# A change to a kernel

A Trainium2 kernel in raw Bass. Each change is traced through the code before it is run; then its result is given, and at the end why.

## The inputs

From the reference program:

~~~python
D_MODEL = 2048
BATCH = 1
SEQ = 256
DEPTH = 1
HEAD_DIM = 128
N_HEAD_SLOTS = 8
DILATED_GROUPS = ((128, 1), (512, 4), (2048, 16))
N_GROUPS = len(DILATED_GROUPS)
ATTN_WIDTH = N_HEAD_SLOTS * HEAD_DIM
POOL_WINDOWS = (2, 4, 8, 16)
N_POOL_GROUPS = len(POOL_WINDOWS)
POOL_WIDTH = D_MODEL // 2
POOL_GROUP = POOL_WIDTH // N_POOL_GROUPS
N_BRANCHES = 2
SPLIT_SIZES = (N_GROUPS * ATTN_WIDTH,
               N_GROUPS * ATTN_WIDTH,
               N_GROUPS * ATTN_WIDTH,
               ATTN_WIDTH,
               POOL_WIDTH,
               POOL_WIDTH,
               N_BRANCHES * D_MODEL)
IN_WIDTH = sum(SPLIT_SIZES)
DEEPNORM_ALPHA = (2.0 * DEPTH) ** 0.25
DEEPNORM_BETA = (8.0 * DEPTH) ** -0.25
LN_EPS = 1e-5
NEG_INF = -1e30
kernel_name = "hybrid_dilated_attn_pool_gated_deepnorm"
_drawn_inputs = setup_inputs
def setup_inputs(seed: int = 0) -> dict:
    key = jax.random.key(seed)
    ks = jax.random.split(key, 11)
    f32 = jnp.float32
    x = jax.random.normal(ks[0], (BATCH, SEQ, D_MODEL), f32)
    w_in = jax.random.normal(ks[1], (DEPTH, D_MODEL, IN_WIDTH), f32) * D_MODEL ** -0.5
    b_gate = jax.random.normal(ks[2], (DEPTH, N_BRANCHES * D_MODEL), f32) * 0.02
    w_pool = jax.random.normal(ks[3], (DEPTH, N_POOL_GROUPS, POOL_GROUP, POOL_GROUP), f32) * POOL_GROUP ** -0.5
    pool_scale = 1.0 + 0.02 * jax.random.normal(ks[4], (DEPTH, POOL_WIDTH), f32)
    w_proj_attn = jax.random.normal(ks[5], (DEPTH, ATTN_WIDTH, D_MODEL), f32) * ATTN_WIDTH ** -0.5 * DEEPNORM_BETA
    w_proj_pool = jax.random.normal(ks[6], (DEPTH, POOL_WIDTH, D_MODEL), f32) * POOL_WIDTH ** -0.5 * DEEPNORM_BETA
    w_out = jax.random.normal(ks[7], (DEPTH, D_MODEL, D_MODEL), f32) * D_MODEL ** -0.5 * DEEPNORM_BETA
    ln_gamma = 1.0 + 0.02 * jax.random.normal(ks[8], (DEPTH, D_MODEL), f32)
    ln_beta = 0.02 * jax.random.normal(ks[9], (DEPTH, D_MODEL), f32)
    return {"x": x, "w_in": w_in, "b_gate": b_gate, "w_pool": w_pool, "pool_scale": pool_scale,
            "w_proj_attn": w_proj_attn, "w_proj_pool": w_proj_pool, "w_out": w_out,
            "ln_gamma": ln_gamma, "ln_beta": ln_beta}
def setup_inputs(seed=0):
    import zlib
    import numpy as np
    out = dict(_drawn_inputs(seed))
    spreads = {}
    factors = {'b_gate': 8.0,
     'pool_scale': 8.0,
     'w_proj_attn': 3.109,
     'ln_gamma': 2.862,
     'ln_beta': 2.783}
    for name, (base, spread) in spreads.items():
        noise = np.random.default_rng([zlib.crc32(name.encode()), seed]).standard_normal(out[name].shape)
        drawn = base * np.exp(spread * noise) if base else spread * noise
        out[name] = __import__('jax').numpy.asarray(drawn.astype(out[name].dtype))
    for name, factor in factors.items():
        out[name] = (out[name] * factor).astype(out[name].dtype)
    return out
~~~

## The kernel

This version passes the check below. Parts that the changes do not touch are left out, as marked.

~~~python
from contextlib import ExitStack
import numpy as np
import concourse.bass as bass
from concourse import mybir
F32 = mybir.dt.float32
F32R = mybir.dt.float32r
ALU = mybir.AluOpType
ACT = mybir.ActivationFunctionType
P = 128
SEQ = 256
D_MODEL = 2048
HEADS = 8
HEAD_DIM = 128
DILATED = ((128, 1), (512, 4), (2048, 16))
GROUPS = len(DILATED)
POOL_WINDOWS = (2, 4, 8, 16)
POOL_GROUP = 256
POOL_WIDTH = D_MODEL // 2
POOL_TILES = POOL_WIDTH // P
POOL_STEPS = 4
POOL_COEFS = POOL_STEPS + 1
LN_EPS = 1e-5
ALPHA = 2.0 ** 0.25
SCALE = HEAD_DIM ** -0.5
NEG_INF = -1e30
TT = SEQ // P
KT = D_MODEL // P
OT = D_MODEL // P
HALF = KT // 2
CHUNK = KT * P
RING = 3
AHEAD = 2
WARM_UP = 17
A_STEPS, A_CHUNKS = HEADS, 12
B_STEPS, B_CHUNKS = 4, 12
A_BANKED = A_CHUNKS - GROUPS - 1
POOL_MAP = A_STEPS * A_CHUNKS
B_FIRST = POOL_MAP + 1
C_FIRST = B_FIRST + B_STEPS * B_CHUNKS
CHUNKS = C_FIRST + OT
BLOCK = 512
ROWS = 5
BLOCKS = D_MODEL // BLOCK
BLOCK_CHUNKS = OT // BLOCKS
BLOCK_KT = KT // BLOCK_CHUNKS
FROM = 1
V_FIRST, Z_ATTN, U_POOL, Z_POOL = 6, 9, 10, 11
SCORES_AFTER, SOFTMAX_SUM, PT_AFTER, PT_SPLIT = 6, 7, 8, 9
assert V_FIRST % RING == 0 and GROUPS == RING
S0 = GROUPS * P
THIRD = 512 + GROUPS * SEQ
S1 = GROUPS * SEQ
PTW = SEQ + P
PAD = 16
def banked(j):
    return j - min(max(j - V_FIRST, 0), GROUPS) - int(j > U_POOL)
def layer_kernel(nc, xt_d, x_d, stream_d, bias_d, scale_d, gamma_d, rows_d, row_kind_d, ident_d, mask_d,
                 coef_d, inv_d, out_d):
    with ExitStack() as ctx:
        def sem(name):
            return ctx.enter_context(nc.semaphore(name))
        def psum(name, shape):
            return ctx.enter_context(nc.psum_tensor(name, shape, F32))
        arena = ctx.enter_context(nc.sbuf_tensor("arena", [P, 206 * 256], F32))
# ... lines 65 to 67 left out
        def place(at, items):
            made = []
            for name, shape, dt in items:
                made.append(nc.alloc_sbuf_tensor_at(name, [P] + shape, dt, offset=at))
                at += 4 * int(np.prod(shape))
            return at, made
# ... lines 74 to 105 left out
        _, (xt_raw,) = place(at_phase, [("xt_raw", [KT, SEQ], F32)])
        _, (zeros,) = place(at_ya, [("zeros", [512], F32R)])
        end_b, (yp, merged) = place(at_phase, [
            ("yp", [POOL_TILES, 2, SEQ], F32R), ("merged", [OT, 2, SEQ], F32R)])
        _, (yp_f,) = place(end_b - 2 * 2 * SEQ * 4, [("yp_f", [2, 2 * SEQ], F32)])
        _, (res,) = place(at_p, [("res", [TT, D_MODEL], F32)])
        _, (gamma, rows) = place(at_ya, [("gamma", [D_MODEL], F32), ("rows", [D_MODEL], F32)])
        _, (rows_hi, rows_signed) = place(at_phase, [
            ("rows_hi", [D_MODEL], F32), ("rows_signed", [D_MODEL], F32)])
        _, (shift_rows, row_parts) = place(at_szp, [
            ("shift_rows", [TT, P], F32R), ("row_parts", [D_MODEL], F32R)])
        assert max(end_a, end_b) <= nc.sbuf_usable_end, (end_a, end_b, nc.sbuf_usable_end)
        proj_ps = psum("proj_ps", [P, 2, 512])
# ... lines 119 to 123 left out
        def block_sum(c, t):
            return (value_ps, mixed_ps)[t] if c % 2 == 0 else attn_ps[:, (2 + t) * 512:(3 + t) * 512]
        def norm_shift(t, c):
            if t == 0:
                return attn_ps[:, c * 512:(c + 1) * 512] if c < 2 else proj_ps[:, c - 2, :]
            return block_sum(c // 2, c % 2)
        x_landed = [sem(f"x_landed{q}") for q in range(4)]
        consts_landed = sem("consts_landed")
        tail_landed = sem("tail_landed")
        first_half_landed = [sem(f"first_half_landed{n}") for n in range(2)]
        raw_landed = [sem(f"raw_landed{s}") for s in range(RING)]
        zeros_ready = sem("zeros_ready")
        x_hi_done = sem("x_hi_done")
        x_lo_done = sem("x_lo_done")
        hi_split = sem("hi_split")
        lo_split = sem("lo_split")
        chunk_done = sem("chunk_done")
        act_evac = sem("act_evac")
# ... lines 142 to 176 left out
        N_CONSTS = 6
        CONSTS = 16 * N_CONSTS
        block = ctx.enter_context(nc.Block())
        def landed(eng, n, j, i, per):
            eng.wait_ge(raw_landed[(n + j) % RING], 16 * ((n + j) // RING + 1) + i * (16 * per // RING))
        @block.sync
        def _(sp):
            def load(slot, chunk):
                sp.dma_start(w_raw[:, slot, :], stream_d[chunk, :, :]).then_inc(raw_landed[slot], 16)
            def load_x(q):
                sp.dma_start(xt_raw[:, 4 * q:4 * q + 4, :], xt_d[q, :, :, :]).then_inc(x_landed[q], 16)
            def load_half(n, half):
                cols = slice(half * HALF * P, (half + 1) * HALF * P)
                sp.dma_start(w_raw[:, n, cols], stream_d[n, :, cols]).then_inc(
                    (first_half_landed[n], raw_landed[n])[half], 16)
            load_x(0)
            load_half(0, 0)
            load_x(1)
            load_half(0, 1)
            load_x(2)
            load_x(3)
            load_half(1, 0)
            load_half(1, 1)
            load(2, 2)
            for dst, src in ((ident[:, :], ident_d), (coef[:, :], coef_d), (gate_bias[:, :], bias_d),
                             (pool_scale[:, :], scale_d), (mask[:, :], mask_d), (inv[:, :, :], inv_d)):
                sp.dma_start(dst, src).then_inc(consts_landed, 16)
            whole = (CHUNKS - RING) // RING
            with sp.Fori(0, whole) as i:
                for j in range(RING):
                    sp.wait_ge(lo_split, i * (2 * RING) + 2 * (j + 1))
                    sp.dma_start(w_raw[:, j, :],
                                 stream_d[bass.ds(i * RING + (RING + j), 1), :, :]
                                 .rearrange("a p n -> (a p) n")).then_inc(raw_landed[j], 16)
            for n in range(RING * (whole + 1), CHUNKS):
                sp.wait_ge(lo_split, 2 * (n - RING + 1))
                load(n % RING, n)
            for n in range(TT * BLOCKS):
                sp.wait_ge(out_ready, n + 1)
                t, cols = n // BLOCKS, slice(n % BLOCKS * BLOCK, (n % BLOCKS + 1) * BLOCK)
                sp.dma_start(out_d[t, :, cols], res[:, t, cols]).then_inc(out_landed, 16)
            sp.wait_ge(out_landed, 16 * TT * BLOCKS)
        @block.tensor
        def _(pe):
            mm, turn = nc.tensor.matmul, nc.tensor.transpose
            ring_hi = w_hi[:, :, :].rearrange("p r c -> p (r c)")
            ring_lo = w_lo[:, :, :].rearrange("p r c -> p (r c)")
            def product(out, a_hi, a_lo, b_hi, b_lo, first=True, last=True):
                mm(out, a_hi, b_hi, start=first, stop=False)
                mm(out, a_hi, b_lo, start=False, stop=False)
                return mm(out, a_lo, b_hi, start=False, stop=last)
            def chunk(n, j, i, per, moving, between=None):
                slot = (n + j) % RING
                for half in range(2):
                    pe.wait_ge(lo_split, 2 * (n + j) + half + 1 + i * (2 * per))
                    for k in range(half * HALF, (half + 1) * HALF):
                        if between:
                            between(k)
                        bank, tile, first, last = moving(k)
                        cols = slice(k * P, (k + 1) * P)
                        done = product(bank, w_hi[:, slot, cols], w_lo[:, slot, cols],
                                       tile[:, 0, :], tile[:, 1, :], first, last)
                done.then_inc(chunk_done, 1)
            def next_bank(j, i):
                pe.wait_ge(proj_free, FROM + banked(j) + i * A_BANKED)
                if j == Z_POOL:
                    pe.wait_ge(u_copied, i + 1)
            def from_x(bank):
                return lambda k: (proj_ps[:, bank, 0:SEQ], xt[:, k, :, :], k == 0, k == KT - 1)
            def x_arrives(k):
                if k % 4 == 0:
                    pe.wait_ge(x_lo_done, k // 4 + 1)
            def scores(i):
                pe.wait_ge(proj_free, FROM + V_FIRST + i * A_BANKED)
                pe.wait_ge(pt_split, FROM + i * GROUPS)
                q = slice(0, P)
                for g in range(GROUPS):
                    out = (attn_ps[:, 0:512] if g < 2 else attn_ps[:, THIRD:THIRD + 2 * P]).rearrange(
                        "p (a c) -> p a c", a=2)
                    cols = slice(g * P, (g + 1) * P) if g < 2 else q
                    mm(out[:, :, cols], q_hi[:, g, q], keys[:, g, :, 0:P], start=True, stop=False)
                    mm(out[:, 1, cols], q_lo[:, g, q], keys[:, g, 0, 0:P], start=False, stop=True)
                q = slice(P, SEQ)
                for g in range(GROUPS):
                    at = 512 + g * SEQ
                    done = product(attn_ps[:, at:at + SEQ], q_hi[:, g, q], q_lo[:, g, q],
                                   keys[:, g, 0, :], keys[:, g, 1, :])
                done.then_inc(scores_ready, 1)
            def turn_probs(i):
                pe.wait_ge(consts_landed, CONSTS)
                pe.wait_ge(probs_ready, i * 2 + 2)
                for g in range(GROUPS):
                    at = g * 512
                    turn(attn_ps[:, at:at + P], s_sb[:, g * P:(g + 1) * P], ident[:, :])
                    for kt in range(2):
                        src = S0 + g * SEQ + kt * P
                        done = turn(attn_ps[:, at + P + kt * P:at + 2 * P + kt * P],
                                    s_sb[:, src:src + P], ident[:, :])
                    done.then_inc(pt_ready, 1)
            def values(j, i):
                n = V_FIRST + j
                pe.wait_ge(lo_split, 2 * n + 2 + i * (2 * A_CHUNKS))
                if j == 0:
                    pe.wait_ge(v_split, FROM + i * TT)
                before, upto = j * KT // GROUPS, (j + 1) * KT // GROUPS
                for k in range(before, upto):
                    cols = slice(k * GROUPS * P, (k + 1) * GROUPS * P)
                    for t in range(TT):
                        tokens = slice(t * P, (t + 1) * P)
                        done = product(v_ps[t][:, :], xt[:, k, 0, tokens], xt[:, k, 1, tokens],
                                       ring_hi[:, cols], ring_lo[:, cols], k == 0, k == KT - 1)
                    if j > 0 and k == before:
                        done.then_inc(chunk_done, 1)
                if j == GROUPS - 1:
                    done.then_inc(chunk_done, 1)
            def mix(i):
                pe.wait_ge(pt_split, FROM + i * GROUPS + GROUPS)
                pe.wait_ge(v_split, FROM + i * TT + TT)
                pe.wait_ge(mixed_free, FROM + i)
                for g in range(GROUPS):
                    v = slice(g * P, (g + 1) * P)
                    for kt in range(TT):
                        queries, cols = ((slice(0, SEQ), slice(0, SEQ)), (slice(P, SEQ), slice(SEQ, PTW)))[kt]
                        done = product(mixed_ps[:, queries], v_hi[:, kt, v], v_lo[:, kt, v],
                                       pt[:, g, 0, cols], pt[:, g, 1, cols],
                                       g == 0 and kt == 0, g == GROUPS - 1 and kt == TT - 1)
                done.then_inc(mixed_ready, 1)
            pe.wait_ge(zeros_ready, 1)
            for _ in range(WARM_UP):
                mm(mixed_ps[:, :], zeros[:, 0:P], zeros[:, :], start=True, stop=True)
            pe.sem_inc(chunk_done, FROM)
            with pe.Fori(0, A_STEPS) as i:
                for j in range(A_CHUNKS):
                    if V_FIRST <= j < V_FIRST + GROUPS:
                        values(j - V_FIRST, i)
                    else:
                        chunk(0, j, i, A_CHUNKS, from_x(j % 2), x_arrives if j == 0 else None)
                    next_bank(j, i)
                    if j == SCORES_AFTER:
                        scores(i)
                    if j == PT_AFTER:
                        turn_probs(i)
                mix(i)
            pe.wait_ge(lo_split, 2 * POOL_MAP + 2)
            pe.wait_ge(pool_split, POOL_TILES)
            slot = POOL_MAP % RING
            for g in range(POOL_TILES // 2):
                for m in range(2):
                    for kk in range(2):
                        cols = slice((g * 2 + kk) * POOL_GROUP + m * P, (g * 2 + kk) * POOL_GROUP + (m + 1) * P)
                        last = product(attn_ps[:, g * 512 + m * SEQ:g * 512 + (m + 1) * SEQ],
                                       w_hi[:, slot, cols], w_lo[:, slot, cols],
                                       p_hi[:, 2 * g + kk, :], p_lo[:, 2 * g + kk, :],
                                       first=(kk == 0), last=(kk == 1))
                last.then_inc(pool_ready if g < POOL_TILES // 2 - 1 else chunk_done, 1)
            pe.wait_ge(proj_free, FROM + A_STEPS * A_BANKED)
            def from_y(k):
                bank, kk = k // HALF, k % HALF
                return (proj_pair[:, bank, :], (ya, yp)[bank][:, kk, :, :],
                        kk == 0, kk == HALF - 1)
            with pe.Fori(0, B_STEPS) as i:
                for j in range(B_CHUNKS):
                    d, z = j // 3, j % 3
                    if z < 2:
                        pe.wait_ge(tanh_done, 2 * A_STEPS + 2 * (d - 1) + z + 1 + i * (2 * B_STEPS))
                        chunk(B_FIRST, j, i, B_CHUNKS, from_x(z))
                    else:
# ... lines 344 to 347 left out
            def out_products(n, kk, t):
                c, k = (n - C_FIRST) // BLOCK_CHUNKS, (n - C_FIRST) % BLOCK_CHUNKS * BLOCK_KT + kk
                cols, tokens = slice(kk * BLOCK, (kk + 1) * BLOCK), slice(t * P, (t + 1) * P)
                if k == 0 and c >= 2:
                    pe.wait_ge(rows_added, TT * (c - 2) + t + 1)
                return product(block_sum(c, t)[:, :], merged[:, k, 0, tokens], merged[:, k, 1, tokens],
                               w_hi[:, n % RING, cols], w_lo[:, n % RING, cols], k == 0, k == KT - 1)
# ... lines 355 to 365 left out
            for t in range(TT):
                for kk in range(BLOCK_KT):
                    done = out_products(CHUNKS - 1, kk, t)
                done.then_inc((first_rows_done, chunk_done)[t], 1)
            def turn_row(t):
                pe.wait_ge(shift_ready, t + 1)
                turn((value_ps, mixed_ps)[t][0:ROWS, 0:P], shift_parts[:, t, 0:ROWS],
                     ident[:, :]).then_inc(row_turned, 1)
            def shift_product(t, c):
                mm(norm_shift(t, c)[:, :], shift_rows[0:ROWS, t, :], row_parts[0:ROWS, c * BLOCK:(c + 1) * BLOCK],
                   start=True, stop=True).then_inc(norm_shift_ready, 1)
            turn_row(0)
            pe.wait_ge(rows_split, 1)
# ... lines 379 to 386 left out
        @block.scalar
        def _(act):
            activation = nc.scalar.activation
            def hi_part(slot, half):
                cols = slice(half * HALF * P, (half + 1) * HALF * P)
                activation(w_hi[:, slot, cols], w_raw[:, slot, cols], ACT.Copy).then_inc(hi_split, 1)
            def split_hi(n, j, i, per):
                landed(act, n, j, i, per)
                if n or j >= RING or per:
                    act.wait_ge(chunk_done, FROM + n + j - AHEAD + i * per)
                for half in range(2):
                    hi_part((n + j) % RING, half)
            def projected(n, j, i, per):
                act.wait_ge(chunk_done, FROM + n + j + 1 + i * per)
            for q in range(4):
                act.wait_ge(x_landed[q], 16)
                activation(xt[:, 4 * q:4 * q + 4, 0, :], xt_raw[:, 4 * q:4 * q + 4, :],
                           ACT.Copy).then_inc(x_hi_done, 1)
                if q < 2:
                    act.wait_ge((first_half_landed[0], raw_landed[0])[q], 16)
                    hi_part(0, q)
            for half in range(2):
                act.wait_ge((first_half_landed[1], raw_landed[1])[half], 16)
                hi_part(1, half)
            def exp_probs(i):
                act.wait_ge(max_ready, i + 1)
                for t, cols in ((0, slice(0, S0)), (1, slice(S0, S0 + S1))):
                    activation(s_sb[:, cols], s_sb[:, cols], ACT.Exp, bias=nmax[:, t:t + 1], scale=SCALE,
                               accum_out=den[:, t:t + 1]).then_inc(exp_done, 1)
            def v_hi_parts(i):
                act.wait_ge(chunk_done, FROM + V_FIRST + GROUPS + i * A_CHUNKS)
                for t in range(TT):
                    activation(v_hi[:, t, :], v_ps[t][:, :], ACT.Copy).then_inc(v_hi_done, 1)
            with act.Fori(0, A_STEPS) as i:
                for j in range(A_CHUNKS):
                    if j == SOFTMAX_SUM:
                        exp_probs(i)
                    if j == PT_SPLIT:
                        for g in range(GROUPS):
                            act.wait_ge(pt_ready, i * GROUPS + g + 1)
                            activation(pt[:, g, 0, :], attn_ps[:, g * 512:g * 512 + PTW],
                                       ACT.Copy).then_inc(pt_hi_done, 1)
                    split_hi(0, j + AHEAD, i, A_CHUNKS)
                    if j == V_FIRST + GROUPS - 1:
                        v_hi_parts(i)
                    if j < V_FIRST:
                        projected(0, j, i, A_CHUNKS)
                        activation((q_hi[:, j // 2, :], keys[:, j // 2, 0, :])[j % 2],
                                   proj_ps[:, j % 2, 0:SEQ], ACT.Copy).then_inc(act_evac, 1)
                    if j in (Z_ATTN, Z_POOL):
                        projected(0, j, i, A_CHUNKS)
                        activation(th_gate[:, int(j == Z_POOL), :], proj_ps[:, j % 2, 0:SEQ], ACT.Tanh,
                                   scale=0.5).then_inc(tanh_done, 1)
                    if j == U_POOL:
                        projected(0, j, i, A_CHUNKS)
                        activation(u_pad[:, PAD:PAD + SEQ], proj_ps[:, j % 2, 0:SEQ],
                                   ACT.Copy).then_inc(u_copied, 1)
            split_hi(POOL_MAP, AHEAD, 0, 0)
            act.wait_ge(chunk_done, FROM + POOL_MAP + 1)
            act.dma_start(res[:, :, :], x_d).then_inc(tail_landed, 16)
            for g in range(POOL_TILES // 2):
                act.wait_ge(yp_f_ready, 2 * g + 2)
                activation(yp[:, 2 * g:2 * g + 2, 0, :],
                           yp_f[:, g % 2, :].rearrange("p (m s) -> p m s", m=2), ACT.Copy).then_inc(yp_hi_done, 1)
            act.wait_ge(bias_ready, 1)
            with act.Fori(0, B_STEPS) as i:
                for j in range(B_CHUNKS):
                    split_hi(B_FIRST, j + AHEAD, i, B_CHUNKS)
                    if j % 3 < 2:
                        projected(B_FIRST, j, i, B_CHUNKS)
                        act.wait_ge(pair_free, FROM + j // 3 + i * B_STEPS)
                        activation(th_gate[:, j % 3, :], proj_ps[:, j % 3, 0:SEQ], ACT.Tanh,
                                   bias=half_bias[:, bass.ds(i * 4 + ((j % 3) * OT + j // 3), 1)],
                                   scale=0.5).then_inc(tanh_done, 1)
            act.wait_ge(chunk_done, FROM + C_FIRST)
            act.dma_start(gamma[:, :], gamma_d).then_inc(tail_landed, 16)
            act.dma_start(rows[0:ROWS, :], rows_d).then_inc(tail_landed, 16)
            act.dma_start(row_kind[0:ROWS, 0:2], row_kind_d).then_inc(tail_landed, 16)
            whole = (OT - AHEAD) // RING
            with act.Fori(0, whole) as i:
# ... lines 467 to 478 left out
        def _(dve):
# ... lines 480 to 483 left out
                def ready(self):
                    dve.wait_ge(vec, self.count + (self.i * self.per if self.per else 0))
                def add(self, ins):
                    ins.then_inc(vec, 1)
                    self.count += 1
                def link(self, ins):
                    self.add(ins)
                    self.ready()
            chain = Chain()
            for counted in (proj_free, pt_split, v_split, mixed_free, pair_free):
                dve.sem_inc(counted, FROM)
            def lo_part(slot, half):
                cols = slice(half * HALF * P, (half + 1) * HALF * P)
                tt(w_lo[:, slot, cols], w_raw[:, slot, cols], w_hi[:, slot, cols].bitcast(F32),
                   ALU.subtract).then_inc(lo_split, 1)
            def split_lo(n, j, i, per):
                slot = (n + j) % RING
                for half in range(2):
                    dve.wait_ge(hi_split, 2 * (n + j) + half + 1 + i * (2 * per))
                    lo_part(slot, half)
            def freed(j, i):
                dve.wait_ge(proj_free, FROM + banked(j) + 1 + i * A_BANKED)
            def silu_doubled(dst, z, j, i):
                dve.wait_ge(tanh_done, z + 1 + i * 2)
                stt(out=dst, in0=th_gate[:, z, :], scalar=1.0, in1=proj_ps[:, j % 2, 0:SEQ],
                    op0=ALU.add, op1=ALU.mult).then_inc(proj_free, 1)
            nc.vector.memset(zeros[:, :].bitcast(F32), 0.0).then_inc(zeros_ready, 1)
            for q in range(4):
                dve.wait_ge(x_hi_done, q + 1)
                tt(xt[:, 4 * q:4 * q + 4, 1, :], xt_raw[:, 4 * q:4 * q + 4, :],
                   xt[:, 4 * q:4 * q + 4, 0, :].bitcast(F32), ALU.subtract).then_inc(x_lo_done, 1)
                if q < 2:
                    dve.wait_ge(hi_split, q + 1)
                    lo_part(0, q)
            split_lo(0, 1, 0, 0)
            for pad in (u_pad, pool_a, pool_b):
                chain.add(nc.vector.memset(pad[:, 0:PAD], 0.0))
            chain.ready()
            def masked_max(i):
# ... lines 523 to 533 left out
                chain.link(tt(smax[:, 0:1], smax[:, 0:1], smax[:, 2:3], ALU.max))
                ts(nmax[:, 0:2], smax[:, 0:2], -SCALE, None, ALU.mult).then_inc(max_ready, 1)
            def normalise(i):
                dve.wait_ge(exp_done, i * 2 + 2)
                chain.link(nc.vector.reciprocal(rden[:, 0:2], den[:, 0:2]))
                for t, cols in ((0, slice(0, S0)), (1, slice(S0, S0 + S1))):
                    ts(s_sb[:, cols], s_sb[:, cols], rden[:, t:t + 1], None, ALU.mult).then_inc(probs_ready, 1)
            def pool(h):
                src = u_pad
                for k, dst in enumerate((pool_a, pool_b, pool_a, pool_b)):
                    back = PAD - 2 ** k
                    chain.link(stt(out=dst[:, PAD:PAD + SEQ], in0=src[:, back:back + SEQ],
                                   scalar=coef[:, bass.ds(h * POOL_COEFS + k, 1)],
                                   in1=src[:, PAD:PAD + SEQ], op0=ALU.mult, op1=ALU.add))
                    src = dst
                chain.link(tt(pool_a[:, PAD:2 * PAD], src[:, PAD:2 * PAD], tile_of(inv, h), ALU.mult))
                chain.add(tt(sum_f[:, 0:PAD], pool_a[:, PAD:2 * PAD], u_pad[:, PAD:2 * PAD], ALU.subtract))
                chain.link(stt(out=sum_f[:, PAD:SEQ], in0=src[:, 2 * PAD:PAD + SEQ],
                               scalar=coef[:, bass.ds(h * POOL_COEFS + POOL_STEPS, 1)],
                               in1=u_pad[:, 2 * PAD:PAD + SEQ], op0=ALU.mult, op1=ALU.subtract))
                chain.link(copy(tile_of(p_hi, h), sum_f[:, :]))
                tt(tile_of(p_lo, h), sum_f[:, :], tile_of(p_hi, h).bitcast(F32), ALU.subtract).then_inc(pool_split, 1)
            def tile_of(t, tile):
                return t[:, bass.ds(tile, 1), :].rearrange("p a s -> p (a s)")
            def split(src, parts, tile, signal):
                both = parts[:, bass.ds(tile, 1), :, :].rearrange("p a b s -> p (a b) s")
                chain.link(copy(both[:, 0, :], src))
                tt(both[:, 1, :], src, both[:, 0, :].bitcast(F32), ALU.subtract).then_inc(signal, 1)
            per_a = 17
            start_a = chain.count
            with dve.Fori(0, A_STEPS) as i:
                chain.i, chain.per = i, per_a
                for j in range(A_CHUNKS):
                    if j == SOFTMAX_SUM:
                        normalise(i)
                    if j == PT_SPLIT:
                        for g in range(GROUPS):
                            dve.wait_ge(pt_hi_done, i * GROUPS + g + 1)
                            tt(pt[:, g, 1, :], attn_ps[:, g * 512:g * 512 + PTW],
                               pt[:, g, 0, :].bitcast(F32), ALU.subtract).then_inc(pt_split, 1)
                    if j == Z_POOL:
                        dve.wait_ge(u_copied, i + 1)
                        pool(i)
                    split_lo(0, j + AHEAD, i, A_CHUNKS)
                    if j < V_FIRST:
                        g = j // 2
                        hi, lo = ((q_hi[:, g, :], q_lo[:, g, :]), (keys[:, g, 0, :], keys[:, g, 1, :]))[j % 2]
                        dve.wait_ge(act_evac, j + 1 + i * (2 * GROUPS))
                        tt(lo, proj_ps[:, j % 2, 0:SEQ], hi.bitcast(F32), ALU.subtract).then_inc(proj_free, 1)
                    if j == SCORES_AFTER:
                        masked_max(i)
                    if j == Z_ATTN:
                        silu_doubled(silu_za[:, :], 0, j, i)
                    if j == V_FIRST + GROUPS - 1:
                        for t in range(TT):
                            dve.wait_ge(v_hi_done, i * TT + t + 1)
                            tt(v_lo[:, t, :], v_ps[t][:, :], v_hi[:, t, :].bitcast(F32),
                               ALU.subtract).then_inc(v_split, 1)
                    if j == Z_POOL:
                        silu_doubled(tile_of(szp, i), 1, j, i)
# ... lines 594 to 596 left out
                    op0=ALU.mult, op1=ALU.mult).then_inc(mixed_free, 1)
                dve.wait_ge(mixed_free, FROM + i + 1)
                split(mixed_f[:, :], ya, i, y_split)
            assert chain.count - start_a == per_a, chain.count - start_a
            chain.count, chain.per = start_a + per_a * A_STEPS, 0
            split_lo(POOL_MAP, AHEAD, 0, 0)
            ts(half_bias[:, :], gate_bias[:, :], 0.5, None, ALU.mult).then_inc(bias_ready, 1)
            chain.link(ts(half_scale[:, :], pool_scale[:, :], 0.5, None, ALU.mult))
            dve.wait_ge(proj_free, FROM + A_STEPS * A_BANKED)
            for g in range(POOL_TILES // 2):
                if g < POOL_TILES // 2 - 1:
                    dve.wait_ge(pool_ready, g + 1)
                else:
                    dve.wait_ge(chunk_done, FROM + POOL_MAP + 1)
                if g >= 2:
                    dve.wait_ge(yp_split, g - 1)
# ... lines 613 to 642 left out
            def add_rows(c, t):
                at = res[:, t, c * BLOCK:(c + 1) * BLOCK]
                stt(out=at, in0=at, scalar=ALPHA, in1=block_sum(c, t)[:, :],
                    op0=ALU.mult, op1=ALU.add).then_inc(rows_added, 1)
            def statistics(c, t):
                dve.wait_ge(rows_added, TT * c + t + 1)
                chain.add(nc.vector.bn_stats(stats[:, t, c, :], res[:, t, c * BLOCK:(c + 1) * BLOCK]))
            def times_gamma(c, t):
                at = res[:, t, c * BLOCK:(c + 1) * BLOCK]
                chain.add(tt(at, at, gamma[:, c * BLOCK:(c + 1) * BLOCK], ALU.mult))
            def variance(t):
                chain.ready()
                chain.link(nc.vector.bn_aggr(mv[:, t, 0:2], stats[:, t, :, :].rearrange("p a s -> p (a s)")))
                ts(mv[:, t, 2:3], mv[:, t, 1:2], LN_EPS, None, ALU.add).then_inc(var_ready, 1)
            def token_rstd(t):
                dve.wait_ge(std_ready, t + 1)
                chain.add(nc.vector.reciprocal(rstd[:, 2 + t:3 + t], rstd[:, t:t + 1]))
            def token_shift(t):
                chain.ready()
                for out in (shift[:, t:t + 1], shift_parts[:, t, 0:1].bitcast(F32R),
                            shift_parts[:, t, 1:2].bitcast(F32R)):
                    chain.add(stt(out=out, in0=mv[:, t, 0:1], scalar=-1.0, in1=rstd[:, 2 + t:3 + t],
                                  op0=ALU.mult, op1=ALU.mult))
            def token_shift_lo(t):
                chain.ready()
                tt(shift_parts[:, t, 2:3].bitcast(F32R), shift[:, t:t + 1], shift_parts[:, t, 0:1],
                   ALU.subtract).then_inc(shift_ready, 1)
            def normalise_rows(t, c):
                dve.wait_ge(norm_shift_ready, t * BLOCKS + c + 1)
                at = res[:, t, c * BLOCK:(c + 1) * BLOCK]
                stt(out=at, in0=at, scalar=rstd[:, 2 + t:3 + t], in1=norm_shift(t, c)[:, :],
                    op0=ALU.mult, op1=ALU.add).then_inc(out_ready, 1)
# ... lines 675 to 715 left out
def _mask():
    t, s = np.arange(SEQ)[:, None], np.arange(SEQ)[None, :]
    tiles = []
    for tile in range(TT):
        for window, dilation in DILATED:
            sees = (s <= t) & (t - s <= window) & ((t - s) % dilation == 0)
            m = np.where(sees, 0.0, NEG_INF).astype(np.float32)
            tiles.append(m[tile * P:(tile + 1) * P, :(tile + 1) * P])
    return np.ascontiguousarray(np.concatenate(tiles, axis=1))
def _pool_tables():
    coef = np.zeros((POOL_TILES, POOL_COEFS), np.float32)
    inv = np.zeros((POOL_TILES, PAD), np.float32)
    for tile in range(POOL_TILES):
        w = POOL_WINDOWS[tile * P // POOL_GROUP]
        coef[tile, :int(np.log2(w))] = 1.0
        coef[tile, POOL_STEPS] = 1.0 / w
        inv[tile] = 1.0 / np.minimum(np.arange(1, PAD + 1), w).astype(np.float32)
    return (np.ascontiguousarray(np.broadcast_to(coef.reshape(1, -1), (P, POOL_TILES * POOL_COEFS))),
            np.ascontiguousarray(np.broadcast_to(inv.reshape(1, POOL_TILES, PAD), (P, POOL_TILES, PAD))))
def _tiles(w):
    k, n = w.shape
    return w.reshape(k // P, P, n // P, P).transpose(2, 1, 0, 3)
def _stream(w_in, w_pool, w_proj_attn, w_proj_pool, w_out):
    cols = _tiles(w_in)
    qkv = GROUPS * HEADS
    z_attn, u_pool, z_pool = 3 * qkv, 3 * qkv + HEADS, 3 * qkv + HEADS + POOL_TILES
    gates = z_pool + POOL_TILES
    stream = np.empty((CHUNKS, P, CHUNK), np.float32)
    n = 0
    for h in range(HEADS):
        order = [part * qkv + g * HEADS + h for g in range(GROUPS) for part in range(2)]
        order += [None] * GROUPS + [z_attn + h, u_pool + h, z_pool + h]
        for j, tile in enumerate(order):
            if tile is not None:
                stream[n + j] = cols[tile].reshape(P, CHUNK)
        values = cols[2 * qkv + h:3 * qkv:HEADS].transpose(1, 2, 0, 3).reshape(P, GROUPS, CHUNK)
        stream[n + V_FIRST:n + V_FIRST + GROUPS] = values.transpose(1, 0, 2)
        n += A_CHUNKS
    stream[n] = w_pool.reshape(4, 2, P, POOL_GROUP).transpose(2, 0, 1, 3).reshape(P, CHUNK)
    n += 1
    attn, pool = _tiles(w_proj_attn), _tiles(w_proj_pool)
    last = w_out.reshape(BLOCK_CHUNKS, BLOCK_KT, P, BLOCKS, BLOCK).transpose(3, 0, 2, 1, 4)
    for d in range(OT):
        stream[n] = cols[gates + d].reshape(P, CHUNK)
        stream[n + 1] = cols[gates + OT + d].reshape(P, CHUNK)
        stream[n + 2] = np.concatenate([attn[d], pool[d]], axis=1).reshape(P, CHUNK)
        n += 3
    stream[n:] = last.reshape(OT, P, CHUNK)
    return stream
def kernel(x, w_in, b_gate, w_pool, pool_scale, w_proj_attn, w_proj_pool, w_out, ln_gamma, ln_beta):
# ... lines 766 to 770 left out
                                   ln_gamma, ln_beta))
    coef, inv = _pool_tables()
    arrays = {
        "xt": x.T.reshape(4, 4, P, SEQ).transpose(0, 2, 1, 3),
        "x_rows": x.reshape(TT, P, D_MODEL).transpose(1, 0, 2),
        "weights": _stream(w_in, w_pool, w_proj_attn, w_proj_pool, w_out),
        "gate_bias": b_gate.reshape(2 * OT, P).T,
# ... lines 778 to 788 left out
    args = [nc.dram_tensor(k, v.shape, mybir.dt.from_np(v.dtype), kind="ExternalInput").ap()
            for k, v in arrays.items()]
    args.append(nc.dram_tensor("out_rows", (TT, P, D_MODEL), F32, kind="ExternalOutput").ap())
# ... lines 792 to 795 left out
~~~

## The check

Each version is built for the chip and then run in the instruction-level simulator with its race detector on. The run must end, and the outputs must be finite and agree with the reference within bounds. A version can fail by a data race, a semaphore race, a deadlock, NaN or inf, wrong values, a read of memory that it has not written, or a refusal by the build. The simulator fills memory that was never written with NaN and refuses most reads of bytes that still belong to an earlier tile.

## Change 1, to the kernel above

~~~diff
--- before.py
+++ after.py
@@ -30,7 +30,8 @@
 CHUNK = KT * P
 RING = 3
 AHEAD = 2
-WARM_UP = 17
+WARM_UP = 10
+PIECES = ((0, 2), (2, 4), (4, 8), (8, 12), (12, 16))
 A_STEPS, A_CHUNKS = HEADS, 12
 B_STEPS, B_CHUNKS = 4, 12
 A_BANKED = A_CHUNKS - GROUPS - 1
@@ -127,10 +128,13 @@
             if t == 0:
                 return attn_ps[:, c * 512:(c + 1) * 512] if c < 2 else proj_ps[:, c - 2, :]
             return block_sum(c // 2, c % 2)
-        x_landed = [sem(f"x_landed{q}") for q in range(4)]
+        x_landed = [sem(f"x_landed{q}") for q in range(len(PIECES))]
         consts_landed = sem("consts_landed")
         tail_landed = sem("tail_landed")
-        first_half_landed = [sem(f"first_half_landed{n}") for n in range(2)]
+        piece_landed = [[sem(f"piece_landed{n}_{q}") for q in range(len(PIECES) - 1)] for n in range(2)]
+        half_landed = sem("half_landed")
+        piece_hi_done = sem("piece_hi_done")
+        piece_lo_done = sem("piece_lo_done")
         raw_landed = [sem(f"raw_landed{s}") for s in range(RING)]
         zeros_ready = sem("zeros_ready")
         x_hi_done = sem("x_hi_done")
@@ -177,6 +181,11 @@
         N_CONSTS = 6
         CONSTS = 16 * N_CONSTS
         block = ctx.enter_context(nc.Block())
+        LAST = len(PIECES) - 1
+        def piece_cols(q):
+            return slice(PIECES[q][0] * P, PIECES[q][1] * P)
+        def piece_arrival(n, q):
+            return raw_landed[n] if q == LAST else piece_landed[n][q]
         def landed(eng, n, j, i, per):
             eng.wait_ge(raw_landed[(n + j) % RING], 16 * ((n + j) // RING + 1) + i * (16 * per // RING))
         @block.sync
@@ -184,25 +193,32 @@
             def load(slot, chunk):
                 sp.dma_start(w_raw[:, slot, :], stream_d[chunk, :, :]).then_inc(raw_landed[slot], 16)
             def load_x(q):
-                sp.dma_start(xt_raw[:, 4 * q:4 * q + 4, :], xt_d[q, :, :, :]).then_inc(x_landed[q], 16)
-            def load_half(n, half):
+                k = slice(*PIECES[q])
+                sp.dma_start(xt_raw[:, k, :], xt_d[:, k, :]).then_inc(x_landed[q], 16)
+            def load_piece(n, q):
+                sp.dma_start(w_raw[:, n, piece_cols(q)], stream_d[n, :, piece_cols(q)]).then_inc(
+                    piece_arrival(n, q), 16)
+            load_x(0)
+            load_x(1)
+            load_piece(0, 1)
+            load_piece(1, 1)
+            for q in range(2, len(PIECES)):
+                load_x(q)
+                load_piece(0, q)
+                load_piece(1, q)
+            for half, signal in enumerate((half_landed, raw_landed[2])):
                 cols = slice(half * HALF * P, (half + 1) * HALF * P)
-                sp.dma_start(w_raw[:, n, cols], stream_d[n, :, cols]).then_inc(
-                    (first_half_landed[n], raw_landed[n])[half], 16)
-            load_x(0)
-            load_half(0, 0)
-            load_x(1)
-            load_half(0, 1)
-            load_x(2)
-            load_x(3)
-            load_half(1, 0)
-            load_half(1, 1)
-            load(2, 2)
+                sp.dma_start(w_raw[:, 2, cols], stream_d[2, :, cols]).then_inc(signal, 16)
+            sp.wait_ge(lo_split, 2)
+            load(0, RING)
             for dst, src in ((ident[:, :], ident_d), (coef[:, :], coef_d), (gate_bias[:, :], bias_d),
                              (pool_scale[:, :], scale_d), (mask[:, :], mask_d), (inv[:, :, :], inv_d)):
                 sp.dma_start(dst, src).then_inc(consts_landed, 16)
+            for j in range(1, RING):
+                sp.wait_ge(lo_split, 2 * (j + 1))
+                load(j, RING + j)
             whole = (CHUNKS - RING) // RING
-            with sp.Fori(0, whole) as i:
+            with sp.Fori(1, whole) as i:
                 for j in range(RING):
                     sp.wait_ge(lo_split, i * (2 * RING) + 2 * (j + 1))
                     sp.dma_start(w_raw[:, j, :],
@@ -225,17 +241,17 @@
                 mm(out, a_hi, b_hi, start=first, stop=False)
                 mm(out, a_hi, b_lo, start=False, stop=False)
                 return mm(out, a_lo, b_hi, start=False, stop=last)
-            def chunk(n, j, i, per, moving, between=None):
+            def k_tile(bank, tile, slot, k, first, last):
+                cols = slice(k * P, (k + 1) * P)
+                return product(bank, w_hi[:, slot, cols], w_lo[:, slot, cols],
+                               tile[:, 0, :], tile[:, 1, :], first, last)
+            def chunk(n, j, i, per, moving):
                 slot = (n + j) % RING
                 for half in range(2):
                     pe.wait_ge(lo_split, 2 * (n + j) + half + 1 + i * (2 * per))
                     for k in range(half * HALF, (half + 1) * HALF):
-                        if between:
-                            between(k)
                         bank, tile, first, last = moving(k)
-                        cols = slice(k * P, (k + 1) * P)
-                        done = product(bank, w_hi[:, slot, cols], w_lo[:, slot, cols],
-                                       tile[:, 0, :], tile[:, 1, :], first, last)
+                        done = k_tile(bank, tile, slot, k, first, last)
                 done.then_inc(chunk_done, 1)
             def next_bank(j, i):
                 pe.wait_ge(proj_free, FROM + banked(j) + i * A_BANKED)
@@ -243,9 +259,19 @@
                     pe.wait_ge(u_copied, i + 1)
             def from_x(bank):
                 return lambda k: (proj_ps[:, bank, 0:SEQ], xt[:, k, :, :], k == 0, k == KT - 1)
-            def x_arrives(k):
-                if k % 4 == 0:
-                    pe.wait_ge(x_lo_done, k // 4 + 1)
+            def first_chunks():
+                for q, (before, upto) in enumerate(PIECES):
+                    pe.wait_ge(x_lo_done, q + 1)
+                    for n in range(2):
+                        if q == LAST:
+                            pe.wait_ge(lo_split, 2 * n + 2)
+                        else:
+                            pe.wait_ge(piece_lo_done, 2 * q + n + 1)
+                        for k in range(before, upto):
+                            bank, tile, first, last = from_x(n)(k)
+                            done = k_tile(bank, tile, n, k, first, last)
+                        if q == LAST:
+                            done.then_inc(chunk_done, 1)
             def scores(i):
                 pe.wait_ge(proj_free, FROM + V_FIRST + i * A_BANKED)
                 pe.wait_ge(pt_split, FROM + i * GROUPS)
@@ -305,18 +331,24 @@
             for _ in range(WARM_UP):
                 mm(mixed_ps[:, :], zeros[:, 0:P], zeros[:, :], start=True, stop=True)
             pe.sem_inc(chunk_done, FROM)
-            with pe.Fori(0, A_STEPS) as i:
+            def head(i, first):
                 for j in range(A_CHUNKS):
-                    if V_FIRST <= j < V_FIRST + GROUPS:
+                    if first and j < 2:
+                        if j == 0:
+                            first_chunks()
+                    elif V_FIRST <= j < V_FIRST + GROUPS:
                         values(j - V_FIRST, i)
                     else:
-                        chunk(0, j, i, A_CHUNKS, from_x(j % 2), x_arrives if j == 0 else None)
+                        chunk(0, j, i, A_CHUNKS, from_x(j % 2))
                     next_bank(j, i)
                     if j == SCORES_AFTER:
                         scores(i)
                     if j == PT_AFTER:
                         turn_probs(i)
                 mix(i)
+            head(0, True)
+            with pe.Fori(1, A_STEPS) as i:
+                head(i, False)
             pe.wait_ge(lo_split, 2 * POOL_MAP + 2)
             pe.wait_ge(pool_split, POOL_TILES)
             slot = POOL_MAP % RING
@@ -387,6 +419,9 @@
         @block.scalar
         def _(act):
             activation = nc.scalar.activation
+            for n in range(2):
+                act.dma_start(w_raw[:, n, piece_cols(0)], stream_d[n, :, piece_cols(0)]).then_inc(
+                    piece_landed[n][0], 16)
             def hi_part(slot, half):
                 cols = slice(half * HALF * P, (half + 1) * HALF * P)
                 activation(w_hi[:, slot, cols], w_raw[:, slot, cols], ACT.Copy).then_inc(hi_split, 1)
@@ -398,16 +433,19 @@
                     hi_part((n + j) % RING, half)
             def projected(n, j, i, per):
                 act.wait_ge(chunk_done, FROM + n + j + 1 + i * per)
-            for q in range(4):
+            for q, (before, upto) in enumerate(PIECES):
                 act.wait_ge(x_landed[q], 16)
-                activation(xt[:, 4 * q:4 * q + 4, 0, :], xt_raw[:, 4 * q:4 * q + 4, :],
-                           ACT.Copy).then_inc(x_hi_done, 1)
-                if q < 2:
-                    act.wait_ge((first_half_landed[0], raw_landed[0])[q], 16)
-                    hi_part(0, q)
-            for half in range(2):
-                act.wait_ge((first_half_landed[1], raw_landed[1])[half], 16)
-                hi_part(1, half)
+                activation(xt[:, before:upto, 0, :], xt_raw[:, before:upto, :], ACT.Copy).then_inc(x_hi_done, 1)
+                for n in range(2):
+                    act.wait_ge(piece_arrival(n, q), 16)
+                    hi = activation(w_hi[:, n, piece_cols(q)], w_raw[:, n, piece_cols(q)], ACT.Copy)
+                    if q == LAST:
+                        hi.then_inc(hi_split, 2)
+                    else:
+                        hi.then_inc(piece_hi_done, 1)
+            for half, arrival in enumerate((half_landed, raw_landed[2])):
+                act.wait_ge(arrival, 16)
+                hi_part(2, half)
             def exp_probs(i):
                 act.wait_ge(max_ready, i + 1)
                 for t, cols in ((0, slice(0, S0)), (1, slice(S0, S0 + S1))):
@@ -417,7 +455,7 @@
                 act.wait_ge(chunk_done, FROM + V_FIRST + GROUPS + i * A_CHUNKS)
                 for t in range(TT):
                     activation(v_hi[:, t, :], v_ps[t][:, :], ACT.Copy).then_inc(v_hi_done, 1)
-            with act.Fori(0, A_STEPS) as i:
+            def head(i, first):
                 for j in range(A_CHUNKS):
                     if j == SOFTMAX_SUM:
                         exp_probs(i)
@@ -426,7 +464,8 @@
                             act.wait_ge(pt_ready, i * GROUPS + g + 1)
                             activation(pt[:, g, 0, :], attn_ps[:, g * 512:g * 512 + PTW],
                                        ACT.Copy).then_inc(pt_hi_done, 1)
-                    split_hi(0, j + AHEAD, i, A_CHUNKS)
+                    if not first or j > 0:
+                        split_hi(0, j + AHEAD, i, A_CHUNKS)
                     if j == V_FIRST + GROUPS - 1:
                         v_hi_parts(i)
                     if j < V_FIRST:
@@ -441,6 +480,9 @@
                         projected(0, j, i, A_CHUNKS)
                         activation(u_pad[:, PAD:PAD + SEQ], proj_ps[:, j % 2, 0:SEQ],
                                    ACT.Copy).then_inc(u_copied, 1)
+            head(0, True)
+            with act.Fori(1, A_STEPS) as i:
+                head(i, False)
             split_hi(POOL_MAP, AHEAD, 0, 0)
             act.wait_ge(chunk_done, FROM + POOL_MAP + 1)
             act.dma_start(res[:, :, :], x_d).then_inc(tail_landed, 16)
@@ -508,14 +550,22 @@
                 stt(out=dst, in0=th_gate[:, z, :], scalar=1.0, in1=proj_ps[:, j % 2, 0:SEQ],
                     op0=ALU.add, op1=ALU.mult).then_inc(proj_free, 1)
             nc.vector.memset(zeros[:, :].bitcast(F32), 0.0).then_inc(zeros_ready, 1)
-            for q in range(4):
+            for q, (before, upto) in enumerate(PIECES):
                 dve.wait_ge(x_hi_done, q + 1)
-                tt(xt[:, 4 * q:4 * q + 4, 1, :], xt_raw[:, 4 * q:4 * q + 4, :],
-                   xt[:, 4 * q:4 * q + 4, 0, :].bitcast(F32), ALU.subtract).then_inc(x_lo_done, 1)
-                if q < 2:
-                    dve.wait_ge(hi_split, q + 1)
-                    lo_part(0, q)
-            split_lo(0, 1, 0, 0)
+                tt(xt[:, before:upto, 1, :], xt_raw[:, before:upto, :], xt[:, before:upto, 0, :].bitcast(F32),
+                   ALU.subtract).then_inc(x_lo_done, 1)
+                for n in range(2):
+                    if q == LAST:
+                        dve.wait_ge(hi_split, 2 * n + 2)
+                    else:
+                        dve.wait_ge(piece_hi_done, 2 * q + n + 1)
+                    lo = tt(w_lo[:, n, piece_cols(q)], w_raw[:, n, piece_cols(q)],
+                            w_hi[:, n, piece_cols(q)].bitcast(F32), ALU.subtract)
+                    if q == LAST:
+                        lo.then_inc(lo_split, 2)
+                    else:
+                        lo.then_inc(piece_lo_done, 1)
+            split_lo(0, 2, 0, 0)
             for pad in (u_pad, pool_a, pool_b):
                 chain.add(nc.vector.memset(pad[:, 0:PAD], 0.0))
             chain.ready()
@@ -561,8 +611,7 @@
                 tt(both[:, 1, :], src, both[:, 0, :].bitcast(F32), ALU.subtract).then_inc(signal, 1)
             per_a = 17
             start_a = chain.count
-            with dve.Fori(0, A_STEPS) as i:
-                chain.i, chain.per = i, per_a
+            def head(i, first):
                 for j in range(A_CHUNKS):
                     if j == SOFTMAX_SUM:
                         normalise(i)
@@ -574,7 +623,8 @@
                     if j == Z_POOL:
                         dve.wait_ge(u_copied, i + 1)
                         pool(i)
-                    split_lo(0, j + AHEAD, i, A_CHUNKS)
+                    if not first or j > 0:
+                        split_lo(0, j + AHEAD, i, A_CHUNKS)
                     if j < V_FIRST:
                         g = j // 2
                         hi, lo = ((q_hi[:, g, :], q_lo[:, g, :]), (keys[:, g, 0, :], keys[:, g, 1, :]))[j % 2]
@@ -597,6 +647,12 @@
                     op0=ALU.mult, op1=ALU.mult).then_inc(mixed_free, 1)
                 dve.wait_ge(mixed_free, FROM + i + 1)
                 split(mixed_f[:, :], ya, i, y_split)
+            head(0, True)
+            assert chain.count - start_a == per_a, chain.count - start_a
+            chain.count, chain.per = start_a, per_a
+            with dve.Fori(1, A_STEPS) as i:
+                chain.i = i
+                head(i, False)
             assert chain.count - start_a == per_a, chain.count - start_a
             chain.count, chain.per = start_a + per_a * A_STEPS, 0
             split_lo(POOL_MAP, AHEAD, 0, 0)
@@ -771,7 +827,7 @@
                                    ln_gamma, ln_beta))
     coef, inv = _pool_tables()
     arrays = {
-        "xt": x.T.reshape(4, 4, P, SEQ).transpose(0, 2, 1, 3),
+        "xt": x.T.reshape(KT, P, SEQ).transpose(1, 0, 2),
         "x_rows": x.reshape(TT, P, D_MODEL).transpose(1, 0, 2),
         "weights": _stream(w_in, w_pool, w_proj_attn, w_proj_pool, w_out),
         "gate_bias": b_gate.reshape(2 * OT, P).T,
~~~

### Trace

1. The hunks, in order.
 - `WARM_UP` goes from 17 to 10. `PIECES` cuts the 16 k-tiles into 2, 2, 4, 4 and 4.
 - Semaphores: `x_landed` has 5 entries, `piece_landed` is 2 by 4, and `half_landed`, `piece_hi_done` and `piece_lo_done` are new. `first_half_landed` goes.
 - Helpers `LAST`=4, `piece_cols` and `piece_arrival` are added.
 - SP loads x and chunks 0 and 1 by pieces, and chunk 2 by halves. Chunks 3, 4 and 5 are loaded outside the loop, with constants after chunk 3. The refill loop starts at 1.
 - PE: `k_tile`, `first_chunks`, and head 0 peeled from the loop.
 - ACT: two DMAs of piece 0, piecewise hi parts, slot 2 hi in the prologue, head 0 peeled.
 - DVE: piecewise lo parts, slot 2 lo in the prologue, head 0 peeled, chain counts reset.
 - Host: `xt` becomes [P, KT, SEQ].

2. Layout of x. `x.T.reshape(KT, P, SEQ).transpose(1, 0, 2)` gives [128,16,256], so `xt_d[:, k, :]` for `slice(0, 2)` is [128,2,256]. That equals `xt_raw[:, k, :]`. Element (p,k,s) is x[s, k*128+p], as the old [4,128,4,256] form gave. The five pieces cover 0..16 without overlap.

3. Are all bytes of the first three slots written? ACT issues columns 0:256 of slots 0 and 1, signalling `piece_landed[n][0]`. SP issues q=1 for both slots, then q=2, 3 and 4, the last signalling `raw_landed[n]`. Slot 2 comes in two halves, under `half_landed` and `raw_landed[2]`. Each piece has its own semaphore, so the Trainium skill's DMA warning about two transfers filling one count does not bite. ACT waits 16 on each before reading, and on both slot 2 semaphores before `hi_part(2, half)`.

4. Refill counts. After the prologue `raw_landed[s]` is 16 for each slot. `load(0, 3)` brings slot 0 to 32; `split_hi(0, 3)` waits 16*(3//3+1)=32. Could its increments satisfy the earlier wait for 16 prematurely? It is issued only after `sp.wait_ge(lo_split, 2)`, which follows ACT's hi copy and hence ACT's wait. Slots 1 and 2 have the same chain at 4 and 6.
 CHUNKS is 96+1+48+16=161, and whole is 158//3=52. Loop trip 1 loads chunks 6, 7 and 8, waiting 8, 10 and 12; trip 51 loads 156, 157 and 158. The tail starts at 3*53=159. No chunk is lost or repeated.

5. Split counts. ACT adds 2 to `hi_split` for slot 0, 2 for slot 1 and 1+1 for slot 2, totalling 6. DVE waits 2, 4, then 5 and 6 in `split_lo(0, 2, ...)`. `lo_split` likewise reaches 2, 4, 5 and 6. The next hi half makes 7, which `split_lo(0, 3)` expects. Values 1 and 3 are skipped, but the only readers of chunks 0 and 1 wait for 2 and 4.
 `piece_hi_done` and `piece_lo_done` rise in the order (q,n), so 2q+n+1 runs 1 to 8 and matches.
 Is an increment of 2 legal? The Trainium skill's overview says compute semaphores increment by 1, beside the DMA step of 16. The language's rule says compute increments can be 1, which does not clearly exclude 2. This remains a small risk.

6. Does `lo_split >= 2` cover all reads of raw slot 0 before `load(0, 3)` overwrites it? The 2 is attached only to the final DVE piece; pieces 0 to 3 signal `piece_lo_done`, which SP does not read. ACT's raw reads are covered because DVE waits on `piece_hi_done` or `hi_split` for each one. DVE's earlier subtracts precede the final one on the same queue. The Trainium skill says VectorE is strict FIFO and that the pipe drains before the next op starts. Its warning that the drain does not make read-after-write safe concerns visibility of written data; here the hazard is overwriting sources already read. With increments firing at completion, the final piece's increment follows the earlier pieces on this in-order queue. The order holds, resting on queue order rather than a counted wait.

7. PE first chunks. For q=0 it waits `x_lo_done` 1 and `piece_lo_done` 1, then runs k=0,1 into bank 0. It then waits 2 and runs k=0,1 into bank 1. At q=2 the counts are 3, 5 and 6; at q=4 they are 5 with `lo_split` 2, then 4. DVE waited for the hi values, so the hi operands are ordered too.
 Two accumulation groups are open at once. `proj_ps` is [P,2,512] fp32, so bank 0 and bank 1 are distinct 2 KiB banks; clearing bits in one leaves the other alone. Each group has `start` at k=0 and `stop` on its last product.

8. After `first_chunks`, `chunk_done` is FROM+1, then FROM+2. `next_bank(0, 0)` needs FROM, which DVE gives at its start. `next_bank(1, 0)` needs FROM+1, the evacuation of bank 0, before chunk 2 writes that bank. ACT and DVE evacuate bank 0 at j=0 while PE writes only bank 1. At Fori i=1, j=0, `chunk` waits `lo_split` 25 and 26, chunk 12's numbers.

9. Ring reuse in w_hi and w_lo. ACT and DVE skip j=0 of head 0, whose work is chunk 2, done already. At j=1 ACT runs chunk 3 into slot 0 after `chunk_done >= FROM+1`. PE signals that after waiting every lo piece of chunk 0, so neither w_hi nor w_lo still has an older user there. At j=11 chunk 13 is split; trip i=1, j=0 begins with chunk 14 and waits 16*(2//3+1)+64=80 on slot 2. That is chunks 2, 5, 8, 11 and 14: five loads.

10. Can SP stall the start? It issues all its own loads of x and of chunks 0 to 2 before its first wait. Constants follow `lo_split` 2, which depends on none of them. ACT's own DMAs come before its waits. PE's 10 warm-up products need only `zeros_ready`. No cycle appears. Constants arrive later, but `turn_probs` waits `CONSTS`; the corresponding wait in `masked_max` lies in partly omitted lines.

11. DVE chain. Three pad memsets make `start_a` 3. Head 0 runs with integer i=0 and adds 17, to 20; the first assert checks it. The reset to 3 with `per` 17 makes trip 1 begin at 3+17=20, and trip 7 ends at 139. The final assignment gives 3+17*8=139. Chain's initial `per` lies in omitted lines, but the pad `chain.ready()` already used it outside a loop. `bass.ds(0, 1)` addresses tile 0.

12. xt_raw shares `at_phase` with later buffers. ACT's first q write follows `chunk_done` FROM+1, which follows `x_lo_done` 5, so all raw x reads are over. The prologue's activations stay in SBUF and its DMAs go from DRAM into SBUF, with matching shapes. Ten extra semaphores are a small addition; the full total cannot be formed.

13. Arithmetic is unchanged: the same three products accumulate in k order into each bank. Fewer warm-ups affect only clocking. The riskiest new access is `load(0, RING)` over slot 0, closed by `sp.wait_ge(lo_split, 2)` with DVE's FIFO order; a strict view of that order would make it a data race. The increment of 2 is the lesser doubt. The forecast is a pass.

Verdict before the run: it passes the check (chance of passing: 82 in 100).

### Result

The version passed the check.

## Why change 1 passed

A near version failed with a data race:

~~~text
PsumBankConflict: PSUM bank conflict (core 0): PE WRITE(proj_ps) and the earlier Activation READ(proj_ps) both use PSUM bank 0, partitions 0-31, and nothing orders them: the earlier instruction is Activation instruction #20 and engine PE is only synchronized with Activation instructions through #18.
Prior Instruction I-2758 : ACT Activation wait:S[chunk_done]>=2 out=[dt.float32r@q_hi_77_set:[[768, 128], [1, 256]]] in=[dt.float32@proj_ps_set:[[1024, 128], [1, 256]], 0, 1, 0] func=ActivationFunctionType.Copy  update:S[act_evac]++1
[cut]
~~~

From that version to this one:

~~~diff
--- before.py
+++ after.py
@@ -337,6 +337,5 @@
                         if j == 0:
                             first_chunks()
-                        continue
-                    if V_FIRST <= j < V_FIRST + GROUPS:
+                    elif V_FIRST <= j < V_FIRST + GROUPS:
                         values(j - V_FIRST, i)
                     else:
~~~

The easiest break is the write after `first_chunks`. `chunk(0, 2, ...)` uses `from_x(0)`, so it restarts `proj_ps` bank 0 while the ACT copy to `q_hi` and the DVE subtract of chunk 0 may still read it. The passing code calls `next_bank(j, i)` for j=0 and j=1 too: at j=1 it waits `proj_free` >= FROM+banked(1) = 2. FROM itself gives 1, and the second increment comes from the DVE subtract, which first waits `act_evac`. One wait therefore orders PE after both readers.

In the near version, `continue` skipped `next_bank` for j=0 and j=1. Chunk 2 then waited only `lo_split` 5 and 6, which `split_lo(0, 2, 0, 0)` posts before the evacuation of chunk 0. The message names the ACT read I-2758, which waits `chunk_done` >= 2 and writes `q_hi`, and a PE write of bank 0; the writer is likely chunk 2's first product. PE was synchronized with ACT only through #18, and the read is #20. The `elif` restores the call.

The kernel before the change ran `next_bank` after every chunk of the head loop. The deciding rule, two engines on one bank and quadrant must be ordered, is in the PSUM page and in the message. The pass is a simulator result and settles nothing about the chip.

The trace in hindsight. The forecast was right. Step 8 decided it: `next_bank(1, 0)` needs FROM+1 before chunk 2 writes bank 0, which is the wait the near version lost. Step 6 is false where it says "the pipe drains before the next op starts": the VectorE page adds that an op that is not held starts earlier. The order it needs rests on FIFO and on the increment at completion. Step 13 ranks `load(0, RING)` as riskiest; the near run shows the bank 0 rewrite broke there. The result settles, for the simulator, step 5's doubt about an increment of 2 and step 6's doubt about the refill. Step 12's overlap at `at_phase` and step 11's initial Chain state rest partly on left-out lines.

To carry over. When a loop's first trip is peeled and a special path replaces some of its steps, check that the bank-release wait at the end of each replaced step still runs before the next matmul group restarts that PSUM bank.
